# Redistribution of the vector engine's depthwise-convolution taps over the projection and attention stages, with line wrapping, two semaphore renames and an unused-constant removal

A Trainium2 kernel in raw Bass, reviewed for correctness before it was run.

## The reference

~~~python
import jax, jax.numpy as jnp
from jax import lax
import numpy as np
D_MODEL = 1024
BATCH = 1
SEQ = 512
DEPTH = 2
N_HEADS = 16
N_KV_HEADS = 2
HEAD_DIM = 64
GROUP = N_HEADS // N_KV_HEADS
ROT_DIM = HEAD_DIM // 4
ROPE_THETA = 500000.0
WINDOW = 128
BLOCK = 128
CONV_CH = D_MODEL // 2
CONV_WIDTH = 31
D_FF = -(-(8 * D_MODEL) // (3 * 256)) * 256
EPS = 1e-6
Q_W = N_HEADS * HEAD_DIM
KV_W = N_KV_HEADS * HEAD_DIM
IN_W = Q_W + 2 * KV_W + 2 * CONV_CH + 2 * D_MODEL
SPLITS = tuple(int(s) for s in np.cumsum([Q_W, KV_W, KV_W, CONV_CH, CONV_CH, D_MODEL])[:])
def rmsnorm(x, g):
    xf = x.astype(jnp.float32)
    y = xf * lax.rsqrt(jnp.mean(xf * xf, axis=-1, keepdims=True) + EPS)
    return (y * g.astype(jnp.float32)).astype(x.dtype)
def layernorm(x, g, b):
    xf = x.astype(jnp.float32)
    mu = jnp.mean(xf, axis=-1, keepdims=True)
    var = jnp.mean(jnp.square(xf - mu), axis=-1, keepdims=True)
    y = (xf - mu) * lax.rsqrt(var + EPS)
    return (y * g.astype(jnp.float32) + b.astype(jnp.float32)).astype(x.dtype)
def rope_tables(seq):
    inv_freq = ROPE_THETA ** (-jnp.arange(0, ROT_DIM, 2, dtype=jnp.float32) / ROT_DIM)
    ang = jnp.arange(seq, dtype=jnp.float32)[:, None] * inv_freq[None, :]
    return jnp.cos(ang), jnp.sin(ang)
def partial_rope(x, cos, sin):
    half = ROT_DIM // 2
    c = cos[None, :, None, :].astype(x.dtype)
    s = sin[None, :, None, :].astype(x.dtype)
    x1, x2, xp = x[..., :half], x[..., half:ROT_DIM], x[..., ROT_DIM:]
    return jnp.concatenate([x1 * c - x2 * s, x2 * c + x1 * s, xp], axis=-1)
def sliding_window_attention(q, k, v, sinks):
    B, T = q.shape[0], q.shape[1]
    nb = T // BLOCK
    qb = q.reshape(B, nb, BLOCK, N_KV_HEADS, GROUP, HEAD_DIM)
    def band(t):
        tp = jnp.pad(t, ((0, 0), (BLOCK, 0), (0, 0), (0, 0)))
        tp = tp.reshape(B, nb + 1, BLOCK, N_KV_HEADS, HEAD_DIM)
        return jnp.concatenate([tp[:, :-1], tp[:, 1:]], axis=2)
    kb, vb = band(k), band(v)
    scale = HEAD_DIM ** -0.5
    s = jnp.einsum('bnqkgd,bnskd->bnkgqs', qb, kb,
                   preferred_element_type=jnp.float32) * scale
    qi = jnp.arange(BLOCK)[:, None]
    sj = jnp.arange(2 * BLOCK)[None, :]
    rel = qi + BLOCK - sj
    kpos = jnp.arange(nb)[:, None, None] * BLOCK - BLOCK + sj
    mask = (rel >= 0) & (rel < WINDOW) & (kpos >= 0)
    s = jnp.where(mask[None, :, None, None], s, -jnp.inf)
    sink = sinks.astype(jnp.float32).reshape(N_KV_HEADS, GROUP)[None, None, :, :, None, None]
    m = jnp.maximum(jnp.max(s, axis=-1, keepdims=True), sink)
    p = jnp.exp(s - m)
    p = p / (jnp.sum(p, axis=-1, keepdims=True) + jnp.exp(sink - m))
    o = jnp.einsum('bnkgqs,bnskd->bnqkgd', p.astype(v.dtype), vb)
    return o.reshape(B, T, N_HEADS * HEAD_DIM)
def conformer_conv(u, ug, w_dw, b_dw, ln_g, ln_b, w_pw):
    a = u * jax.nn.sigmoid(ug)
    y = lax.conv_general_dilated(
        a, w_dw[:, None, :].astype(a.dtype), window_strides=(1,),
        padding=[(CONV_WIDTH - 1, 0)],
        dimension_numbers=('NWC', 'WIO', 'NWC'),
        feature_group_count=CONV_CH) + b_dw.astype(a.dtype)
    y = layernorm(y, ln_g, ln_b)
    y = jax.nn.silu(y)
    return jnp.einsum('btc,cd->btd', y, w_pw)
def first_inputs(seed: int = 0) -> dict:
    key = jax.random.key(seed)
    ks = jax.random.split(key, 16)
    f32 = jnp.float32
    def nrm(k, shape, scale):
        return jax.random.normal(k, shape, f32) * scale
    return {
        "x": nrm(ks[0], (BATCH, SEQ, D_MODEL), 1.0),
        "norm_mix": 1.0 + nrm(ks[1], (DEPTH, D_MODEL), 0.02),
        "w_in": nrm(ks[2], (DEPTH, D_MODEL, IN_W), D_MODEL ** -0.5),
        "q_norm": 1.0 + nrm(ks[3], (DEPTH, HEAD_DIM), 0.02),
        "k_norm": 1.0 + nrm(ks[4], (DEPTH, HEAD_DIM), 0.02),
        "sinks": nrm(ks[5], (DEPTH, N_HEADS), 0.5),
        "conv_w": nrm(ks[6], (DEPTH, CONV_WIDTH, CONV_CH), CONV_WIDTH ** -0.5),
        "conv_b": nrm(ks[7], (DEPTH, CONV_CH), 0.02),
        "conv_ln_g": 1.0 + nrm(ks[8], (DEPTH, CONV_CH), 0.02),
        "conv_ln_b": nrm(ks[9], (DEPTH, CONV_CH), 0.02),
        "w_conv_out": nrm(ks[10], (DEPTH, CONV_CH, D_MODEL), CONV_CH ** -0.5),
        "w_out": nrm(ks[11], (DEPTH, D_MODEL, D_MODEL), D_MODEL ** -0.5),
        "norm_ffn": 1.0 + nrm(ks[12], (DEPTH, D_MODEL), 0.02),
        "w_gate_up": nrm(ks[13], (DEPTH, D_MODEL, 2 * D_FF), D_MODEL ** -0.5),
        "w_down": nrm(ks[14], (DEPTH, D_FF, D_MODEL), D_FF ** -0.5),
    }
def first_block(x, norm_mix, w_in, q_norm, k_norm, sinks, conv_w, conv_b, conv_ln_g,
              conv_ln_b, w_conv_out, w_out, norm_ffn, w_gate_up, w_down):
    B, T = x.shape[0], x.shape[1]
    cos, sin = rope_tables(T)
    for l in range(DEPTH):
        h = rmsnorm(x, norm_mix[l])
        proj = jnp.einsum('btd,de->bte', h, w_in[l])
        q, k, v, u, ug, ga, gb = jnp.split(proj, SPLITS, axis=-1)
        q = q.reshape(B, T, N_HEADS, HEAD_DIM)
        k = k.reshape(B, T, N_KV_HEADS, HEAD_DIM)
        v = v.reshape(B, T, N_KV_HEADS, HEAD_DIM)
        q = partial_rope(rmsnorm(q, q_norm[l]), cos, sin)
        k = partial_rope(rmsnorm(k, k_norm[l]), cos, sin)
        a_out = sliding_window_attention(q, k, v, sinks[l])
        c_out = conformer_conv(u, ug, conv_w[l], conv_b[l], conv_ln_g[l],
                               conv_ln_b[l], w_conv_out[l])
        merged = jax.nn.sigmoid(ga) * a_out + jax.nn.sigmoid(gb) * c_out
        x = x + jnp.einsum('btd,de->bte', merged, w_out[l])
        h2 = rmsnorm(x, norm_ffn[l])
        gu = jnp.einsum('btd,df->btf', h2, w_gate_up[l])
        g, up = jnp.split(gu, 2, axis=-1)
        x = x + jnp.einsum('btf,fd->btd', jax.nn.silu(g) * up, w_down[l])
    return x
DEPTH_2 = 1
CHUNK = 128
RET_HEADS = 4
RET_DK = 128
RET_DV = 256
RET_QK_W = RET_HEADS * RET_DK
RET_V_W = RET_HEADS * RET_DV
SGU_GROUPS = 4
SGU_W = 1024
SGU_GW = SGU_W // SGU_GROUPS
D_FF_2 = 2816
CONV_W = 3
ROPE_BASE = 10000.0
IN_SPLITS = (RET_QK_W, RET_QK_W, RET_V_W, RET_V_W, SGU_W, SGU_W, D_MODEL, D_MODEL)
IN_W_2 = sum(IN_SPLITS)
def _rmsnorm(x, g):
    xf = x.astype(jnp.float32)
    y = xf * lax.rsqrt(jnp.mean(xf * xf, axis=-1, keepdims=True) + EPS)
    return (y * g.astype(jnp.float32)).astype(x.dtype)
def _layernorm(x, g=None, b=None):
    xf = x.astype(jnp.float32)
    mu = jnp.mean(xf, axis=-1, keepdims=True)
    var = jnp.mean(jnp.square(xf - mu), axis=-1, keepdims=True)
    y = (xf - mu) * lax.rsqrt(var + EPS)
    if g is not None:
        y = y * g.astype(jnp.float32) + b.astype(jnp.float32)
    return y.astype(x.dtype)
def _rotary(t):
    S, d = t.shape[1], t.shape[-1]
    half = d // 2
    inv_freq = 1.0 / (ROPE_BASE ** (jnp.arange(half, dtype=jnp.float32) / half))
    ang = jnp.arange(S, dtype=jnp.float32)[:, None] * inv_freq[None, :]
    cos = jnp.cos(ang)[None, :, None, :].astype(t.dtype)
    sin = jnp.sin(ang)[None, :, None, :].astype(t.dtype)
    t1, t2 = t[..., :half], t[..., half:]
    return jnp.concatenate([t1 * cos - t2 * sin, t1 * sin + t2 * cos], axis=-1)
def _to_chunks(t):
    B, S, H, d = t.shape
    return t.reshape(B, S // CHUNK, CHUNK, H, d).transpose(0, 3, 1, 2, 4)
def _from_chunks(t):
    B, H, N, C, d = t.shape
    return t.transpose(0, 2, 3, 1, 4).reshape(B, N * C, H, d)
def _retention_one_direction(q, k, v, log_gamma, strict):
    dt = q.dtype
    idx = jnp.arange(CHUNK, dtype=jnp.float32)
    diff = idx[:, None] - idx[None, :]
    mask = (diff > 0) if strict else (diff >= 0)
    lg = log_gamma[:, None, None]
    dmat = jnp.where(mask[None], jnp.exp(jnp.where(mask, diff, 0.0)[None] * lg), 0.0)
    s = jnp.einsum('bhncd,bhnmd->bhncm', q, k) * dmat[None, :, None].astype(dt)
    intra = jnp.einsum('bhncm,bhnme->bhnce', s, v)
    zeta = jnp.exp((CHUNK - 1.0 - idx)[None, :] * log_gamma[:, None]).astype(dt)
    xi = jnp.exp((idx + 1.0)[None, :] * log_gamma[:, None]).astype(dt)
    decay_c = jnp.exp(CHUNK * log_gamma).astype(dt)[None, :, None, None]
    kv = jnp.einsum('bhnmd,bhnme->nbhde', k, v * zeta[None, :, None, :, None])
    def step(state, kv_n):
        return decay_c * state + kv_n, state
    _, r_prev = lax.scan(step, jnp.zeros_like(kv[0]), kv)
    cross = jnp.einsum('bhncd,nbhde->bhnce', q * xi[None, :, None, :, None], r_prev)
    return intra + cross
def _retention_branch(q, k, v, g, ret_decay_logit, w_ret_o):
    B, S, _ = q.shape
    q = _rotary(q.reshape(B, S, RET_HEADS, RET_DK))
    k = _rotary(k.reshape(B, S, RET_HEADS, RET_DK)) * (RET_DK ** -0.5)
    v = v.reshape(B, S, RET_HEADS, RET_DV)
    log_gamma = jax.nn.log_sigmoid(ret_decay_logit.astype(jnp.float32))
    fwd = _retention_one_direction(_to_chunks(q), _to_chunks(k), _to_chunks(v), log_gamma[0], False)
    qb, kb, vb = (jnp.flip(t, axis=1) for t in (q, k, v))
    bwd = _retention_one_direction(_to_chunks(qb), _to_chunks(kb), _to_chunks(vb), log_gamma[1], True)
    o = _from_chunks(fwd) + jnp.flip(_from_chunks(bwd), axis=1)
    o = _layernorm(o).reshape(B, S, RET_V_W)
    return (o * jax.nn.silu(g)) @ w_ret_o
def _sgu_branch(u, sv, sgu_ln_g, sgu_ln_b, w_spatial, b_spatial, w_sgu_o):
    B, S, _ = u.shape
    u = jax.nn.gelu(u)
    sv = _layernorm(jax.nn.gelu(sv), sgu_ln_g, sgu_ln_b)
    svc = sv.reshape(B, S // CHUNK, CHUNK, SGU_GROUPS, SGU_GW)
    mixed = jnp.einsum('gpq,bnqgc->bnpgc', w_spatial, svc) + b_spatial.T[None, None, :, :, None]
    y = u * mixed.reshape(B, S, SGU_W)
    return y @ w_sgu_o
def _conv_gated_mlp(h, w_up, conv_w, conv_b, w_down):
    hid = h @ w_up
    c = hid.shape[-1]
    hid = lax.conv_general_dilated(
        hid, conv_w.reshape(CONV_W, 1, c), window_strides=(1,),
        padding=((CONV_W // 2, CONV_W // 2),),
        dimension_numbers=('NWC', 'WIO', 'NWC'), feature_group_count=c) + conv_b
    a, b = jnp.split(hid, 2, axis=-1)
    return (jax.nn.gelu(a) * b) @ w_down
def second_inputs(seed: int = 0) -> dict:
    key = jax.random.key(seed)
    ks = jax.random.split(key, 20)
    f32 = jnp.float32
    nrm = lambda k, shape, s: jax.random.normal(k, shape, f32) * s
    gamma0 = 1.0 - 2.0 ** (-5.0 - np.arange(RET_HEADS, dtype=np.float32))
    logit0 = jnp.asarray(np.log(gamma0) - np.log1p(-gamma0), f32)
    return {
        "x": nrm(ks[0], (BATCH, SEQ, D_MODEL), 1.0),
        "g_pre_mix": 1.0 + nrm(ks[1], (D_MODEL,), 0.05),
        "w_in": nrm(ks[2], (D_MODEL, IN_W_2), D_MODEL ** -0.5),
        "ret_decay_logit": logit0[None, :] + nrm(ks[3], (2, RET_HEADS), 0.1),
        "sgu_ln_g": 1.0 + nrm(ks[4], (SGU_W,), 0.05),
        "sgu_ln_b": nrm(ks[5], (SGU_W,), 0.02),
        "w_spatial": nrm(ks[6], (SGU_GROUPS, CHUNK, CHUNK), CHUNK ** -0.5),
        "b_spatial": nrm(ks[7], (SGU_GROUPS, CHUNK), 0.02),
        "w_ret_o": nrm(ks[8], (RET_V_W, D_MODEL), RET_V_W ** -0.5),
        "w_sgu_o": nrm(ks[9], (SGU_W, D_MODEL), SGU_W ** -0.5),
        "w_out": nrm(ks[10], (D_MODEL, D_MODEL), D_MODEL ** -0.5),
        "g_post_mix": 1.0 + nrm(ks[11], (D_MODEL,), 0.05),
        "g_pre_ffn": 1.0 + nrm(ks[12], (D_MODEL,), 0.05),
        "w_up": nrm(ks[13], (D_MODEL, 2 * D_FF_2), D_MODEL ** -0.5),
        "conv_w": nrm(ks[14], (CONV_W, 2 * D_FF_2), CONV_W ** -0.5),
        "conv_b": nrm(ks[15], (2 * D_FF_2,), 0.02),
        "w_down": nrm(ks[16], (D_FF_2, D_MODEL), D_FF_2 ** -0.5),
        "g_post_ffn": 1.0 + nrm(ks[17], (D_MODEL,), 0.05),
    }
def second_block(x, g_pre_mix, w_in, ret_decay_logit, sgu_ln_g, sgu_ln_b, w_spatial, b_spatial,
              w_ret_o, w_sgu_o, w_out, g_post_mix, g_pre_ffn, w_up, conv_w, conv_b, w_down,
              g_post_ffn):
    for _ in range(DEPTH_2):
        h = _rmsnorm(x, g_pre_mix)
        proj = h @ w_in
        q, k, v, g, u, sv, a_ret, a_sgu = jnp.split(proj, list(np.cumsum(IN_SPLITS)[:-1]), axis=-1)
        y_ret = _retention_branch(q, k, v, g, ret_decay_logit, w_ret_o)
        y_sgu = _sgu_branch(u, sv, sgu_ln_g, sgu_ln_b, w_spatial, b_spatial, w_sgu_o)
        merged = jax.nn.sigmoid(a_ret) * y_ret + jax.nn.sigmoid(a_sgu) * y_sgu
        x = x + _rmsnorm(merged @ w_out, g_post_mix)
        h2 = _rmsnorm(x, g_pre_ffn)
        x = x + _rmsnorm(_conv_gated_mlp(h2, w_up, conv_w, conv_b, w_down), g_post_ffn)
    return x
def setup_inputs(seed=0):
    out = dict(first_inputs(seed))
    for name, value in second_inputs(seed + 1).items():
        if name != "x":
            out[name + "_2"] = value
    return out
def reference(
    x, norm_mix, w_in, q_norm, k_norm, sinks, conv_w, conv_b, conv_ln_g, conv_ln_b, w_conv_out,
    w_out, norm_ffn, w_gate_up, w_down, g_pre_mix_2, w_in_2, ret_decay_logit_2, sgu_ln_g_2,
    sgu_ln_b_2, w_spatial_2, b_spatial_2, w_ret_o_2, w_sgu_o_2, w_out_2, g_post_mix_2,
    g_pre_ffn_2, w_up_2, conv_w_2, conv_b_2, w_down_2, g_post_ffn_2,
):
    x = first_block(
        x, norm_mix, w_in, q_norm, k_norm, sinks, conv_w, conv_b, conv_ln_g, conv_ln_b,
        w_conv_out, w_out, norm_ffn, w_gate_up, w_down,
    )
    return second_block(
        x, g_pre_mix_2, w_in_2, ret_decay_logit_2, sgu_ln_g_2, sgu_ln_b_2, w_spatial_2,
        b_spatial_2, w_ret_o_2, w_sgu_o_2, w_out_2, g_post_mix_2, g_pre_ffn_2, w_up_2, conv_w_2,
        conv_b_2, w_down_2, g_post_ffn_2,
    )
_drawn_inputs = setup_inputs
def setup_inputs(seed=0):
    import zlib
    import numpy as np
    out = dict(_drawn_inputs(seed))
    spreads = {}
    factors = {'norm_mix': 3.009,
     'q_norm': 8.0,
     'k_norm': 8.0,
     'sinks': 18.089,
     'conv_ln_g': 3.41,
     'conv_ln_b': 3.681,
     'sgu_ln_b_2': 20.338,
     'b_spatial_2': 19.359,
     'conv_b_2': 4.06,
     'sgu_ln_g_2': 5.611,
     'g_post_mix_2': 3.79,
     'g_pre_ffn_2': 3.029,
     'g_post_ffn_2': 4.334}
    for name, (base, spread) in spreads.items():
        noise = np.random.default_rng([zlib.crc32(name.encode()), seed]).standard_normal(out[name].shape)
        drawn = base * np.exp(spread * noise) if base else spread * noise
        out[name] = __import__('jax').numpy.asarray(drawn.astype(out[name].dtype))
    for name, factor in factors.items():
        out[name] = (out[name] * factor).astype(out[name].dtype)
    return out
~~~

## The kernel before

This version passed the check below.

Parts that the change does not touch are left out, as marked.

~~~python
from contextlib import ExitStack, contextmanager
import concourse.bass as bass
from concourse import mybir
import numpy as np
ALU = mybir.AluOpType
ACT = mybir.ActivationFunctionType
F32 = mybir.dt.float32
F32R = mybir.dt.float32r
AX_X = mybir.AxisListType.X
P = 128
D = 1024
T = 512
KT = D // P
TB = T // P
DEPTH = 2
HEADS, KV_HEADS, HD = 16, 2, 64
QT = HEADS * HD // P
CONV_CH, TAPS = 512, 31
CT = CONV_CH // P
PADW = T + TAPS - 1
FF = 2816
FT = FF // P
EPS = 1e-6
ROT = HD // 4
RH, DK, DV = 4, 128, 256
SGU_G = 4
DWIN = T + (TB - 1) * P
CH = 2048
HALF = FT // 2 * P
TAPS_U, TAPS_KV = (8, 8, 8, 8), 6
TAPS_ATT = (6, 5) + (QT - 2) * (4,) + (14, 6)
VT = CT - 1
assert sum(TAPS_U) + TAPS_KV + sum(TAPS_ATT) == VT * TAPS
TABLES_DURING = {0: (1, 2), 1: (3,)}
LN_EXP = "natural_log_exp_and_others"
L_UG, L_KV, L_QG, L_GB, L_CO, L_OUT, L_GU, L_DOWN = 4, 2, 8, 4, 2, 4, 22, 16
L_CHUNKS = L_UG + L_KV + L_QG + L_GB + L_CO + L_OUT + L_GU + L_DOWN
S_SV, S_U, S_SGU, S_RET, S_AR, S_RO, S_OUT, S_UP, S_DOWN = 4, 4, 8, 12, 4, 4, 4, 22, 16
L_MM = 102
S_CHUNKS = S_SV + S_U + S_SGU + S_RET + S_AR + S_RO + S_OUT + S_UP + S_DOWN
N_CHUNKS = DEPTH * L_CHUNKS + S_CHUNKS
C_ID, C_ONE, C_BD, C_ROT1, C_SEL, C_ROT2, C_MASK = 0, 128, 256, 384, 512, 768, 896
C_N = 1152
A_QN, A_KN, A_SINK, A_CW, A_CB, A_LG, A_LB, A_GF, A_GN = 0, 1, 2, 18, 142, 146, 150, 154, 162
A_N = 170
B_GP, B_GF, B_GO, B_DL, B_G0, B_CV = 0, 8, 16, 24, 32, 40
B_N = B_CV + 8 * FT
class Loops:
    def __init__(self, eng, name, strides):
        self.eng, self.name, self.strides, self.counts, self.n_loops = eng, name, strides, {}, 0
    def park(self, sem):
        self.eng.sem_inc(sem, 1)
    def count(self, sem):
        if sem.name not in self.counts:
            self.counts[sem.name] = Count(self.eng, sem)
# ... lines 56 to 86 left out
def program(nc, W, X, CONST, PARL, PARS, ROPE1, ROPE2, SGT, DIST, OUT, strides):
    with ExitStack() as ctx:
        def sb(name, shape, dt=F32):
            return ctx.enter_context(nc.sbuf_tensor(name, shape, dt))
# ... lines 91 to 114 left out
        def phase(*tensors):
            made = []
            with ExitStack() as inner:
                for name, shape, dt in tensors:
                    made.append(inner.enter_context(nc.sbuf_tensor(name, shape, dt)))
# ... lines 120 to 144 left out
            ("y_hi", [P, KT, T], F32R), ("y_lo", [P, KT, T], F32R))
        (msgu, og, dtab, rope2, rqh, rql, rkh, rkl, rvh, rvl, rph, rpl) = phase(
            ("msgu", [P, KT, T], F32), ("og", [P, KT, T], F32), ("decay", [P, RH, DWIN], F32),
            ("rope2", [P, 2, T], F32), ("rq_hi", [P, T], F32R), ("rq_lo", [P, T], F32R),
            ("rk_hi", [P, T], F32R), ("rk_lo", [P, T], F32R), ("rv_hi", [P, TB, DV], F32R),
            ("rv_lo", [P, TB, DV], F32R), ("rp_hi", [P, TB, T], F32R), ("rp_lo", [P, TB, T], F32R))
        _, _, dist = phase(("msgu_d", [P, KT, T], F32), ("og_d", [P, KT // 2, T], F32), ("dist", [P, 2, DWIN], F32))
        _, _, ogh, ogl, ar = phase(
            ("msgu_", [P, KT, T], F32), ("og_", [P, KT, T], F32), ("og_hi", [P, KT, T], F32R),
            ("og_lo", [P, KT, T], F32R), ("sig_ar", [P, KT, T], F32))
        z, = phase(("z", [P, KT, T], F32))
        def psum(name, shape):
            return ctx.enter_context(nc.psum_tensor(name, shape, F32))
        mm = [psum("mm0", [P, T]), psum("mm1", [P, T])]
        sp = [psum("sp0", [P, 4, 256]), psum("sp1", [P, 4, 256])]
        spf = [t[:, :, :].rearrange("p a b -> p (a b)") for t in sp]
        ob = psum("ob", [P, T])
        mi = psum("misc", [P, T])
        def sem(name):
            return ctx.enter_context(nc.semaphore(name))
        s_x0 = sem("first_tile_loaded")
        s_x1 = sem("x_loaded")
        s_cst = sem("constants_loaded")
        s_par = sem("params_loaded")
        s_tab = sem("tables_loaded")
        s_tab2 = sem("tables2_loaded")
        s_raw = [sem("raw_loaded0"), sem("raw_loaded1")]
        s_whi = sem("w_hi_ready")
        s_w = sem("w_ready")
        s_mm = sem("tile_ready")
        s_half = sem("half_done")
        s_mmf = sem("tile_taken")
        s_ms = sem("misc_ready")
        s_msf = sem("misc_taken")
        s_fn = sem("scalar_value")
        s_val = sem("vector_value")
        s_in = sem("in_ready")
        s_sub = sem("operand_ready")
        s_rot = sem("vector_to_pe")
        s_sqq = sem("head_squares")
        s_sq = sem("square_ready")
        s_sum = sem("square_added")
        s_zs = sem("sum_zeroed")
        s_zero = sem("padding_zeroed")
        s_q = sem("q_ready")
        s_kv = sem("kv_ready")
        s_s = sem("scores_ready")
        s_m = sem("max_ready")
        s_e = sem("exp_ready")
        s_p = sem("probs_ready")
# ... lines 195 to 218 left out
        LEAD = TAPS - 1
# ... lines 220 to 223 left out
        def col(t, c):
            return t[:, c:c + 1] if isinstance(c, int) else t[:, bass.ds(c, 1)]
        def r32(ap):
            return ap.bitcast(F32)
        block = ctx.enter_context(nc.Block())
        @block.sync
        def _(e):
            L = Loops(e, "sp", strides)
            w_free = L.count(s_w)
            def load(n, slot, cols=CH):
                e.wait_ge(s_w, w_free.next())
                e.dma_start(raw[:, slot, 0:cols],
                            W[bass.ds(n, 1), :, 0:cols].rearrange("a p c -> (a p) c")).then_inc(s_raw[slot], 16)
            def stage(n0, pairs, cols=(CH, CH)):
                with L.loop(0, pairs) as i:
                    for c in range(2):
# ... lines 240 to 246 left out
            with L.loop(0, DEPTH) as l:
                n = e.snap(l * L_CHUNKS)
                e.wait_ge(s_in, l * (2 * KT) + KT)
                e.dma_start(parl[:], PARL[bass.ds(l, 1)].rearrange("a p c -> (a p) c")).then_inc(s_par, 16)
                e.dma_start(rope1[:], ROPE1[:]).then_inc(s_par, 16)
                load(n + 2, 0)
# ... lines 253 to 262 left out
            for t, src in ((gtab, SGT[:, 0:D]), (btab, SGT[:, D:2 * D]), (bsp, sg[:, 0]), (wspr, sg[:, 1])):
                e.dma_start(t[:], src).then_inc(s_tab, 16)
            stage(n + 2, (S_SV + S_U + S_SGU) // 2 - 1)
            n += S_SV + S_U + S_SGU
            load(n, 0)
            load(n + 1, 1)
            e.wait_ge(s_mmf, DEPTH * L_MM + 16 + 8 + 8 + 16 + 2)
            e.dma_start(rope2[:], ROPE2[:]).then_inc(s_tab2, 16)
            e.dma_start(dist[:], DIST[:]).then_inc(s_tab2, 16)
            stage(n + 2, (S_RET + S_AR + S_RO + S_OUT + S_UP) // 2 - 1)
            stage(n + S_RET + S_AR + S_RO + S_OUT + S_UP, S_DOWN // 2, (HALF, HALF))
# ... lines 274 to 278 left out
        def _(e):
            L = Loops(e, "pool", strides)
# ... lines 281 to 302 left out
            def add_taps(j0, count):
                for j in range(j0, min(j0 + count, TAPS)):
                    e.wait_ge(s_tap, product.next())
                    if j == 0:
                        e.sem_inc(s_acc, summed.up())
# ... lines 308 to 311 left out
            with L.loop(0, DEPTH) as l:
# ... lines 313 to 315 left out
                for v in (vh, vl):
                    e.memset(r32(v[:, :, :, 0:64]), 0.0).then_inc(s_zero, zero.up())
                    e.memset(r32(v[:, :, :, 128:192]), 0.0).then_inc(s_zero, zero.up())
                newton()
# ... lines 320 to 329 left out
        def _(e):
            L = Loops(e, "act", strides)
# ... lines 332 to 657 left out
            inverse_root(tD[:], rstd[:])
            def gated_conv(m, c, cols=CH):
                tiles.skip(2)
                taken.skip(2)
# ... lines 662 to 689 left out
        def _(e):
            L = Loops(e, "dve", strides)
            whi_in, w_out, tiles, taken = L.count(s_whi), L.count(s_w), L.count(s_mm), L.count(s_mmf)
            misc, misc_taken, fn, val = L.count(s_ms), L.count(s_msf), L.count(s_fn), L.count(s_val)
            in_out, sub, rot, own = L.count(s_in), L.count(s_sub), L.count(s_rot), L.count(s_do)
            zs, zero, qo, kvo, scores = (L.count(s) for s in (s_zs, s_zero, s_q, s_kv, s_s))
            mxs, ex, probs, pthi, ptlo = (L.count(s) for s in (s_m, s_e, s_p, s_pth, s_ptl))
            root, ogs, summed = L.count(s_root), L.count(s_og), L.count(s_acc)
            summed.skip(1)
            o_in, o_taken, gate, gel, par = (L.count(s) for s in (s_o, s_of, s_ga, s_gel, s_par))
            fin = L.count(s_fin)
            e.sem_inc(s_w, 2)
            e.sem_inc(s_mmf, 2)
            e.sem_inc(s_msf, 1)
            e.sem_inc(s_do, 1)
            w_out.skip(2)
            taken.skip(2)
            own.skip(1)
            misc_taken.skip(1)
            tiles.skip(1)
            TT, TS, STT = e.tensor_tensor, e.tensor_scalar, e.scalar_tensor_tensor
            def step(ins):
                ins.then_inc(s_do, own.up())
                e.wait_ge(s_do, own.now())
            def prep(slot, cols=CH):
                e.wait_ge(s_whi, whi_in.next())
                TT(wlo[:, slot, 0:cols], raw[:, slot, 0:cols], r32(whi[:, slot, 0:cols]), ALU.subtract).then_inc(s_w, w_out.up())
            def take(dst, bank, op_in=None):
                e.wait_ge(s_mm, tiles.next())
                TT(dst, mm[bank][:], rstd[:] if op_in is None else op_in, ALU.mult).then_inc(s_mmf, taken.up())
            def mean_square(n, dst):
                e.wait_ge(s_ms, misc.next())
                TS(dst, mi[:], 1.0 / n, EPS, ALU.mult, ALU.add).then_inc(s_msf, misc_taken.up())
            def input_norm(dst, zero=True):
                mean_square(D, dst)
                if zero:
                    e.memset(ssum[:], 0.0).then_inc(s_zs, zs.up())
                e.wait_ge(s_fn, fn.next())
            def lo(dst, src, hi_, out=None):
                e.wait_ge(s_fn, fn.next())
                told = out or sub
                TT(dst, src, r32(hi_), ALU.subtract).then_inc(told.sem, told.up())
            def in_lo(m, g):
                e.wait_ge(s_fn, fn.next())
                STT(tile(xl, m), tile(x, m), g, r32(tile(xh, m)), ALU.mult, ALU.subtract).then_inc(s_in, in_out.up())
            e.memset(ssum[:], 0.0).then_inc(s_zs, zs.up())
            e.wait_ge(s_x0, 32)
            prep(0)
            for k in range(KT):
                in_lo(k, pars[:, B_G0 + k:B_G0 + k + 1])
            prep(1)
# ... lines 741 to 748 left out
            def convolve(count):
                for t, j in taps[at[0]:at[0] + count]:
                    w = parl[:, A_CW + t * TAPS + j:A_CW + t * TAPS + j + 1]
                    a = apad[:, t, j:j + T]
                    if j == 0:
                        TS(y[:, t, :], a, w, parl[:, A_CB + t:A_CB + t + 1], ALU.mult, ALU.add).then_inc(s_do, own.up())
                    else:
                        e.wait_ge(s_do, own.now(own.n - tapped[t]))
                        STT(y[:, t, :], a, w, y[:, t, :], ALU.mult, ALU.add).then_inc(s_do, own.up())
                    tapped[t] = own.n
                at[0] += count
            with L.loop(0, DEPTH) as l:
# ... lines 761 to 764 left out
                for c in range(L_UG):
                    if c == 0:
                        e.wait_ge(s_do, own.now())
                    take(tA[:, 0:T], 0)
                    take(tB[:, 0:T], 1)
                    prep(c % 2, CH if c < L_UG - L_KV else CH // 2)
                    e.wait_ge(s_fn, fn.next())
                    e.wait_ge(s_mmf, taken.now())
                    TT(apad[:, c, LEAD:PADW], tA[:, 0:T], tC[:], ALU.mult).then_inc(s_do, own.up())
                    e.wait_ge(s_do, own.now())
                    convolve(TAPS_U[c])
                kraw = pr[:, 0, 0:2, :].rearrange("p a b -> p (a b)")
                krot = pr[:, 0, 2:4, :].rearrange("p a b -> p (a b)")
                vval = pr[:, 1, 0:2, :].rearrange("p a b -> p (a b)")
                e.wait_ge(s_mm, tiles.next())
                e.tensor_copy(kraw, mm[0][:]).then_inc(s_mmf, taken.up())
                prep(0)
                take(vval, 1)
                e.wait_ge(s_ms, misc.next())
                step(STT(tB[:, 0:T], ems[:], HD * EPS, mi[:], ALU.mult, ALU.add))
                TS(tB[:, 0:T], tB[:, 0:T], 1.0 / HD, None, ALU.mult).then_inc(s_msf, misc_taken.up())
                convolve(TAPS_KV)
                e.wait_ge(s_root, root.next())
                STT(kraw, kraw, parl[:, A_KN:A_KN + 1], tC[:], ALU.mult, ALU.mult).then_inc(s_rot, rot.up())
                before = (4,) * QT + (8, TAPS_ATT[QT + 1])
                for c in range(QT + 2):
                    if c < QT:
                        e.wait_ge(s_ms, misc.next())
                        STT(tB[:, 0:T], ems[:], HD * EPS, mi[:], ALU.mult, ALU.add).then_inc(s_msf, misc_taken.up())
                    if c == 0:
                        e.wait_ge(s_rot, rot.now())
                        step(TT(krot, kraw, rope1[:, 0, :], ALU.mult))
                        e.wait_ge(s_ms, misc.next())
                        TT(tD[:], mi[:], rope1[:, 1, :], ALU.mult).then_inc(s_msf, misc_taken.up())
                        e.wait_ge(s_msf, misc_taken.now())
                        TT(krot, krot, tD[:], ALU.add).then_inc(s_rot, rot.up())
                        e.wait_ge(s_rot, rot.now())
                        prep(1)
                    if c >= 2:
                        for h in range(2):
                            e.wait_ge(s_pth, pthi.next())
                            TT(ptl[:, h, :], spf[h][:, 0:896], r32(pth[:, h, :]), ALU.subtract).then_inc(s_ptl, ptlo.up())
                    if c < QT:
                        convolve(before[c])
                        e.wait_ge(s_root, root.next())
                        tiles.skip(1)
                        if c:
                            e.wait_ge(s_q, qo.now())
                        STT(tD[:], mm[0][:], parl[:, A_QN:A_QN + 1], tC[:], ALU.mult, ALU.mult).then_inc(s_mmf, taken.up())
                        if c == 0:
                            scores.skip(2)
                            kf = (t[:, :, :].rearrange("p a t -> p (a t)") for t in (kl, kh))
                            lo(next(kf), spf[0], next(kf), kvo)
                            lo(vl[:, :, :, 64:128], spf[1][:, 0:T].rearrange("p (b k d) -> p b k d", b=TB, k=2),
                               vh[:, :, :, 64:128], kvo)
                        e.wait_ge(s_mmf, taken.now())
                        TT(tB[:, 0:T], tD[:], rope1[:, 0, :], ALU.mult).then_inc(s_do, own.up())
                        take(ga[:, c, :], 1)
                    else:
                        for d in range(2):
                            take(gb[2 * (c - QT) + d], d)
                            if d == 0:
                                convolve(before[c])
                    if c >= 2:
                        e.wait_ge(s_o, o_in.next())
                        e.wait_ge(s_ga, gate.next())
                        TT(ga[:, c - 2, :], ob[:], ga[:, c - 2, :], ALU.mult).then_inc(s_of, o_taken.up())
                    if 1 <= c <= QT:
                        for h in range(2):
                            e.wait_ge(s_s, scores.next())
                            L.park(s_idle)
                            head = 2 * (c - 1) + h
                            for n in range(TB):
# ... lines 838 to 851 left out
                    for h in range(2):
                        if 1 <= c <= QT:
# ... lines 854 to 857 left out
                            for n in range(TB):
                                p = pr[:, h, n, (P if n == 0 else 0):256]
                                last = TS(p, p, rl[:, 4 * h + n:4 * h + n + 1], None, ALU.mult)
                            last.then_inc(s_p, probs.up())
                    convolve(TAPS_ATT[c] - before[c])
                    if c < QT:
# ... lines 864 to 876 left out
                for t in range(CT):
                    TT(y[:, t, :], y[:, t, :], tB[:, 0:T], ALU.subtract).then_inc(s_val, val.up())
                e.wait_ge(s_fn, fn.next(4))
                step(TT(tA[:, 0:T], tA[:, 0:T], tC[:], ALU.add))
# ... lines 881 to 906 left out
                with L.loop(0, L_OUT // 2) as i:
                    for c in range(2):
                        for d in range(2):
                            m = i * 4 + (2 * c + d)
                            e.wait_ge(s_mm, tiles.next())
                            TT(tile(x, m), mm[d][:], tile(x, m), ALU.add).then_inc(s_mmf, taken.up())
                            in_lo(m, col(parl, m + A_GF))
                            if d:
                                prep(c)
                input_norm(tD[:])
                L.park(s_idle)
                def gated(m, c, cols=CH):
                    take(tA[:, 0:T], 0)
                    take(tB[:, 0:T], 1)
# ... lines 921 to 929 left out
                gated(FT - 1, 1, HALF)
                def down(m, d, cols=HALF):
                    prep(0, cols)
                    e.wait_ge(s_mm, tiles.next())
                    TT(tile(x, m), mm[d][:], tile(x, m), ALU.add).then_inc(s_mmf, taken.up())
                    in_lo(m, col(parl, m + A_GN))
                    prep(1, cols)
# ... lines 937 to 955 left out
            step(TS(tmp, logit, 0.0, None, ALU.min))
            STT(lg[:], pz, -2.0, tmp, ALU.mult, ALU.add).then_inc(s_do, own.up())
            mean_square(D, tD[:])
            e.wait_ge(s_o, o_in.next())
# ... lines 960 to 962 left out
            with L.loop(0, S_SV // 2) as i:
                for c in range(2):
                    for b in range(TB):
                        e.wait_ge(s_mm, tiles.next())
                        TS(sv[:, b, bass.ds(i * 512 + c * 256, 256)], mm[b % 2][:, 0:256],
                           rt[:, b:b + 1], None, ALU.mult).then_inc(s_mmf, taken.up())
                    prep(c)
            e.wait_ge(s_tab, 64)
            lo(wspl[:], wspr[:], wsph[:])
            e.wait_ge(s_gel, gel.next(4 * S_SV))
            for c in range(TB):
                e.bn_stats(st[:, 0, :], sv[:, c, 0:512]).then_inc(s_do, own.up())
                step(e.bn_stats(st[:, 1, :], sv[:, c, 512:1024]))
                step(e.bn_aggr(mv[:, c, :], st[:, :, :].rearrange("p a b -> p (a b)")))
            TS(mv[:, :, 1:2], mv[:, :, 1:2], EPS, None, ALU.add).then_inc(s_val, val.up())
            e.wait_ge(s_fn, fn.next())
            for c in range(S_U):
                step(TS(sv[:, c, :], sv[:, c, :], mv[:, c, 0:1], mv[:, c, 1:2], ALU.subtract, ALU.mult))
                step(TT(sv[:, c, :], sv[:, c, :], gtab[:], ALU.mult))
                TT(sv[:, c, :], sv[:, c, :], btab[:], ALU.add).then_inc(s_val, val.up())
                take(us[:, 2 * c, :], 0)
                if c:
                    fn.skip(2)
                lo(svl[:, c, :], sv[:, c, :], svh[:, c, :])
                take(us[:, 2 * c + 1, :], 1)
                prep(c % 2)
            e.wait_ge(s_fn, fn.next(2))
            for ct in range(KT):
                e.wait_ge(s_mm, tiles.next())
                bias = bsp[:, ct // 2, :].rearrange("p (a q) -> p a q", a=1).broadcast_to([P, TB, P])
                TT(tA[:, 0:T].rearrange("p (a q) -> p a q", a=TB),
                                mm[ct % 2][:].rearrange("p (a q) -> p a q", a=TB), bias, ALU.add).then_inc(s_mmf, taken.up())
                e.wait_ge(s_mmf, taken.now())
                TT(tD[:], tA[:, 0:T], us[:, ct, :], ALU.mult).then_inc(s_val, val.up())
                lo(yl[:, ct, :], tD[:], yh[:, ct, :])
            with L.loop(0, S_SGU // 2) as i:
                take(tA[:, 0:T], 0)
                take(tB[:, 0:T], 1)
                prep(0)
                e.wait_ge(s_fn, fn.next(2))
                for d in range(2):
                    take(tile(msgu, i * 2 + d), d, (tA, tB)[d][:, 0:T])
                prep(1)
            def decay_table(h):
                step(TS(dtab[:, h, :], dist[:, 0, :], lg[:, h:h + 1], None, ALU.mult))
                STT(dtab[:, h, :], dist[:, 1, :], lg[:, RH + h:RH + h + 1], dtab[:, h, :],
                    ALU.mult, ALU.add).then_inc(s_val, val.up())
                fn.skip(1)
            e.wait_ge(s_tab2, 32)
            decay_table(0)
            def v_take(b):
                e.wait_ge(s_mm, tiles.next())
                vt = sq[:, b // 2, DV * (b % 2):DV * (b % 2) + DV]
                TS(vt, mm[b % 2][:, 0:DV], rt[:, b:b + 1], None, ALU.mult).then_inc(s_mmf, taken.up())
                lo(rvl[:, b, :], vt, rvh[:, b, :])
            def rotate(src, scale, dst_hi, dst_lo):
                STT(tC[:], src[:, 0:T], scale, rope2[:, 0, :], ALU.mult, ALU.mult).then_inc(s_do, own.up())
                e.wait_ge(s_ms, misc.next())
                STT(tD[:], mi[:], scale, rope2[:, 1, :], ALU.mult, ALU.mult).then_inc(s_msf, misc_taken.up())
                e.wait_ge(s_msf, misc_taken.now())
                TT(tC[:], tC[:], tD[:], ALU.add).then_inc(s_val, val.up())
                lo(dst_lo[:], tC[:], dst_hi[:], qo)
            def centre():
                e.wait_ge(s_ms, misc.next())
                TS(sq[:, 1, :], mi[:], 1.0 / DV, None, ALU.mult).then_inc(s_msf, misc_taken.up())
                e.wait_ge(s_msf, misc_taken.now())
                TT(tC[:], tC[:], sq[:, 1, :], ALU.subtract).then_inc(s_val, val.up())
                TT(tD[:], tD[:], sq[:, 1, :], ALU.subtract).then_inc(s_val, val.up())
                e.wait_ge(s_fn, fn.next(2))
                TT(sq[:, 0, :], sq[:, 0, :], sq[:, 1, :], ALU.add).then_inc(s_rot, rot.up())
# ... lines 1033 to 1100 left out
            with L.loop(0, S_OUT // 2) as i:
                for c in range(2):
                    for d in range(2):
                        e.wait_ge(s_mm, tiles.next())
                        e.tensor_copy(tile(z, i * 4 + (2 * c + d)), mm[d][:]).then_inc(s_mmf, taken.up())
                    prep(c)
            e.wait_ge(s_mmf, taken.now())
# ... lines 1108 to 1120 left out
            input_norm(tD[:])
            def gated_conv(m, b0, c, cols=CH):
                for hf, src, dst in ((0, tA, tC), (4, tB, tD)):
                    take(src[:, 1:T + 1], hf // 4)
# ... lines 1125 to 1128 left out
                    if hf:
                        last.then_inc(s_do, own.up())
                    else:
                        last.then_inc(s_val, val.up())
                e.wait_ge(s_do, own.now())
                e.wait_ge(s_fn, fn.next())
# ... lines 1135 to 1143 left out
            def down2(m, d, more=True):
                if more:
                    prep(0, HALF)
                e.wait_ge(s_mm, tiles.next())
                e.tensor_copy(tile(z2, m), mm[d][:]).then_inc(s_mmf, taken.up())
                if more:
                    prep(1, HALF)
# ... lines 1151 to 1164 left out
        def _(e):
            L = Loops(e, "pe", strides)
# ... lines 1167 to 1174 left out
            MM = e.matmul
            def mm3(out, ah, al, bh, bl, first, last, **kw):
                MM(out, ah, bh, start=first, stop=False, **kw)
                MM(out, ah, bl, start=False, stop=False, **kw)
                return MM(out, al, bh, start=False, stop=last, **kw)
            def product(bank, slot, at, hi_, lo_, ks, ready=None, first=True, last=True):
                for j, k in enumerate(ks):
                    if ready is not None:
                        e.wait_ge(ready.sem, ready.next())
                    a = slice((at + j) * P, (at + j + 1) * P)
                    ins = mm3(mm[bank][:], whi[:, slot, a], wlo[:, slot, a], hi_[:, k, :], lo_[:, k, :],
                              first and j == 0, last and j == len(ks) - 1)
                return ins
            def out_tile(bank, slot, at, hi_, lo_, n_k, ready=None):
                e.wait_ge(s_mmf, taken.next())
                product(bank, slot, at, hi_, lo_, range(n_k), ready).then_inc(s_mm, tiles.up())
            def small(lhs, rhs, src=None):
                if src is not None:
                    e.wait_ge(src.sem, src.next())
                e.wait_ge(s_msf, misc_taken.next())
                MM(mi[:], lhs, rhs, start=True, stop=True).then_inc(s_ms, misc.up())
            def token_sums():
                e.wait_ge(s_cst, 16)
                e.wait_ge(s_sum, added.next(KT))
                small(ones, ssum[:])
            def pair(hi_, lo_, ready=None, norm=False):
                for c in range(2):
                    e.wait_ge(s_w, w_in.next())
                    for d in range(2):
                        out_tile(d, c, KT * d, hi_, lo_, KT, ready if c == d == 0 else None)
                        if norm and c == d == 0:
                            token_sums()
            def down():
                def two(ready):
                    for d in range(2):
                        e.wait_ge(s_w, w_in.next())
                        e.wait_ge(s_mmf, taken.next())
                        product(d, 0, 0, acth, actl, range(FT // 2), None if d else ready, last=False).then_inc(s_half, half.up())
                        e.wait_ge(s_w, w_in.next())
                        product(d, 1, 0, acth, actl, range(FT // 2, FT), None if d else ready, first=False).then_inc(s_mm, tiles.up())
                two(sub)
                with L.loop(1, KT // 2):
                    two(None)
            def attend(s, h):
                a = slice(64 * h, 64 * h + 64)
                for n in range(TB):
                    k0 = max(n - 1, 0) * P
                    qs = slice(n * P, (n + 1) * P)
                    ks = slice(k0, (n + 1) * P)
                    ins = mm3(sp[h][:, n, (P if n == 0 else 0):256], qh[a, s % 2, qs], ql[a, s % 2, qs],
                              kh[a, s // 4, ks], kl[a, s // 4, ks], True, True)
                ins.then_inc(s_s, scores.up())
            def turn(h):
                e.wait_ge(s_p, probs.next())
                for j in range(TB):
                    ins = e.transpose(spf[h][:, 256 * j:256 * j + P], pr[:, h, j, P:256], ident)
                    if j + 1 < TB:
                        ins = e.transpose(spf[h][:, 256 * j + P:256 * j + 256], pr[:, h, j + 1, 0:P], ident)
                ins.then_inc(s_pt, pt.up())
            def weigh(s):
                e.wait_ge(s_ptl, ptlo.next(2))
                for h in range(2):
                    for j in range(TB):
                        n = 2 * P if j + 1 < TB else P
                        v = slice(64 - 64 * h, 192 - 64 * h)
                        cs = slice(256 * j, 256 * j + n)
                        ins = mm3(ob[:, j * P:j * P + n], vh[:, j, s // 4, v], vl[:, j, s // 4, v],
                                  pth[:, h, cs], ptl[:, h, cs], h == j == 0, h == 1 and j == TB - 1,
                                  skip_group_check=True)
                ins.then_inc(s_o, o_out.up())
            with L.loop(0, DEPTH) as l:
                pair(xh, xl, inp, norm=True)
                with L.loop(1, L_UG // 2):
                    pair(xh, xl)
                e.wait_ge(s_w, w_in.next())
                out_tile(0, 0, 0, xh, xl, KT)
                e.wait_ge(s_w, w_in.next())
                out_tile(1, 1, 0, xh, xl, KT)
                small(bd, sq[:, 1, :], sqq)
                for c in range(QT + 2):
                    e.wait_ge(s_w, w_in.next())
                    out_tile(0, c % 2, 0, xh, xl, KT)
                    if c >= 2:
# ... lines 1258 to 1264 left out
                    if c == 0:
                        e.wait_ge(s_rot, rot.next())
                        for kv in range(2):
                            sel = cst[:, C_SEL + kv * P:C_SEL + (kv + 1) * P]
                            ins = MM(spf[0][:, kv * T:(kv + 1) * T], sel,
                                     pr[:, 0, 2:4, :].rearrange("p a b -> p (a b)"), start=True, stop=True)
                        ins.then_inc(s_s, scores.up())
                        for b in range(TB):
                            ins = e.transpose(spf[1][:, b * P:(b + 1) * P],
                                              pr[:, 1, b // 2, (b % 2) * P:(b % 2) * P + P], ident)
                        ins.then_inc(s_s, scores.up())
                    if c >= 2:
                        weigh(c - 2)
# ... lines 1278 to 1283 left out
                    if c < QT:
                        e.wait_ge(s_mmf, taken.now(-1))
                        small(rot1, tD[:])
                e.wait_ge(s_w, w_in.next())
                out_tile(0, 0, 0, xh, xl, KT)
                out_tile(1, 0, KT, xh, xl, KT)
                small(ones, tA[:, 0:T], rot)
                e.wait_ge(s_w, w_in.next())
                out_tile(0, 1, 0, xh, xl, KT)
                small(ones, tA[:, 0:T], rot)
                out_tile(1, 1, KT, xh, xl, KT)
                for m in range(KT):
                    if m % 4 == 0:
                        e.wait_ge(s_w, w_in.next())
                    out_tile(m % 2, m // 4, CT * (m % 4), cvh, cvl, CT, None if m else sub)
                pair(mh, ml, sub)
# ... lines 1300 to 1304 left out
                down()
            def token_major(slot, bank, b, ready=None):
                e.wait_ge(s_mmf, taken.next())
                ts = slice(b * P, (b + 1) * P)
                for k in range(KT):
                    if ready is not None:
                        e.wait_ge(ready.sem, ready.next())
                    ws = slice(256 * k, 256 * k + 256)
                    ins = mm3(mm[bank][:, 0:256], xh[:, k, ts], xl[:, k, ts], whi[:, slot, ws], wlo[:, slot, ws],
                              k == 0, k == KT - 1)
                ins.then_inc(s_mm, tiles.up())
            e.wait_ge(s_w, w_in.next())
            token_major(0, 0, 0, inp)
            token_sums()
            for b in range(TB):
                ins = MM(ob[:, b:b + 1], ssum[:, b * P:(b + 1) * P], ones[:, 0:1], start=True, stop=True)
            ins.then_inc(s_o, o_out.up())
            for b in range(1, TB):
                token_major(0, b % 2, b)
            e.wait_ge(s_w, w_in.next())
            for b in range(TB):
                token_major(1, b % 2, b)
            with L.loop(1, S_SV // 2):
                for c in range(2):
                    e.wait_ge(s_w, w_in.next())
                    for b in range(TB):
                        token_major(c, b % 2, b)
# ... lines 1332 to 1334 left out
            for ct in range(KT):
                e.wait_ge(s_mmf, taken.next())
                for n in range(TB):
                    ins = mm3(mm[ct % 2][:, n * P:(n + 1) * P], svh[:, n, ct * P:(ct + 1) * P],
                              svl[:, n, ct * P:(ct + 1) * P], wsph[:, ct // 2, :], wspl[:, ct // 2, :], True, True)
                ins.then_inc(s_mm, tiles.up())
            def gate_and_out(ready):
                e.wait_ge(s_w, w_in.next())
                out_tile(0, 0, 0, xh, xl, KT)
                out_tile(1, 0, KT, xh, xl, KT)
                e.wait_ge(s_w, w_in.next())
                out_tile(0, 1, 0, yh, yl, KT, ready)
                out_tile(1, 1, KT, yh, yl, KT)
# ... lines 1348 to 1350 left out
            def retain(hd):
                h = hd % 2
                e.wait_ge(s_w, w_in.next())
                out_tile(0, h, 0, xh, xl, KT)
                if hd:
                    small(ones, sq[:, 0, :], rot)
                out_tile(1, h, KT, xh, xl, KT)
                if hd:
                    small(ones, sq[:, 0, :], rot)
                e.wait_ge(s_w, w_in.next())
                token_major(1 - h, 0, 0)
                small(rot2, tA[:, 0:T])
# ... lines 1363 to 1435 left out
def kernel(**inputs):
# ... lines 1437 to 1439 left out
    W = np.zeros((N_CHUNKS, P, CH), np.float32)
# ... lines 1441 to 1467 left out
    for l in range(DEPTH):
# ... lines 1469 to 1482 left out
        p[:, A_QN] = np.tile(a["q_norm"][l], 2)
        p[:, A_KN] = np.tile(a["k_norm"][l], 2)
# ... lines 1485 to 1528 left out
    for _ in range(2):
        nc = bacc.Bacc("TRN2", target_bir_lowering=False, num_devices=1)
        args = [nc.dram_tensor(f"in_{n}_dram", v.shape, F32, kind="ExternalInput").ap() for n, v in arrays.items()]
        args.append(nc.dram_tensor("out_0_dram", (P, KT, T), F32, kind="ExternalOutput").ap())
# ... lines 1533 to 1537 left out
~~~

## The change

The first block's 31-tap depthwise convolution runs on the vector engine in small portions, placed where that engine would otherwise wait for matmuls. The change moves four taps into the u/ug stage (nine per tile instead of eight), takes one tap from each of six middle attention trips, and gives two more to the last trip. The total stays at 93 taps over three channel tiles. The rest is tidying: long statements are wrapped, two table semaphores get clearer names, and the `AX_X` alias is dropped.

~~~diff
--- before.py
+++ after.py
@@ -5,9 +5,8 @@
 ALU = mybir.AluOpType
 ACT = mybir.ActivationFunctionType
 F32 = mybir.dt.float32
 F32R = mybir.dt.float32r
-AX_X = mybir.AxisListType.X
 P = 128
 D = 1024
 T = 512
 KT = D // P
@@ -26,10 +25,10 @@
 SGU_G = 4
 DWIN = T + (TB - 1) * P
 CH = 2048
 HALF = FT // 2 * P
-TAPS_U, TAPS_KV = (8, 8, 8, 8), 6
-TAPS_ATT = (6, 5) + (QT - 2) * (4,) + (14, 6)
+TAPS_U, TAPS_KV = (9, 9, 9, 9), 6
+TAPS_ATT = (6, 5) + (QT - 2) * (3,) + (14, 8)
 VT = CT - 1
 assert sum(TAPS_U) + TAPS_KV + sum(TAPS_ATT) == VT * TAPS
 TABLES_DURING = {0: (1, 2), 1: (3,)}
 LN_EXP = "natural_log_exp_and_others"
@@ -165,10 +164,10 @@
         s_x0 = sem("first_tile_loaded")
         s_x1 = sem("x_loaded")
         s_cst = sem("constants_loaded")
         s_par = sem("params_loaded")
-        s_tab = sem("tables_loaded")
-        s_tab2 = sem("tables2_loaded")
+        s_tab = sem("sgu_tables_loaded")
+        s_tab2 = sem("ret_tables_loaded")
         s_raw = [sem("raw_loaded0"), sem("raw_loaded1")]
         s_whi = sem("w_hi_ready")
         s_w = sem("w_ready")
         s_mm = sem("tile_ready")
@@ -712,9 +711,10 @@
                 ins.then_inc(s_do, own.up())
                 e.wait_ge(s_do, own.now())
             def prep(slot, cols=CH):
                 e.wait_ge(s_whi, whi_in.next())
-                TT(wlo[:, slot, 0:cols], raw[:, slot, 0:cols], r32(whi[:, slot, 0:cols]), ALU.subtract).then_inc(s_w, w_out.up())
+                TT(wlo[:, slot, 0:cols], raw[:, slot, 0:cols], r32(whi[:, slot, 0:cols]),
+                   ALU.subtract).then_inc(s_w, w_out.up())
             def take(dst, bank, op_in=None):
                 e.wait_ge(s_mm, tiles.next())
                 TT(dst, mm[bank][:], rstd[:] if op_in is None else op_in, ALU.mult).then_inc(s_mmf, taken.up())
             def mean_square(n, dst):
@@ -785,9 +785,9 @@
                 TS(tB[:, 0:T], tB[:, 0:T], 1.0 / HD, None, ALU.mult).then_inc(s_msf, misc_taken.up())
                 convolve(TAPS_KV)
                 e.wait_ge(s_root, root.next())
                 STT(kraw, kraw, parl[:, A_KN:A_KN + 1], tC[:], ALU.mult, ALU.mult).then_inc(s_rot, rot.up())
-                before = (4,) * QT + (8, TAPS_ATT[QT + 1])
+                before = (3,) * QT + (8, TAPS_ATT[QT + 1])
                 for c in range(QT + 2):
                     if c < QT:
                         e.wait_ge(s_ms, misc.next())
                         STT(tB[:, 0:T], ems[:], HD * EPS, mi[:], ALU.mult, ALU.add).then_inc(s_msf, misc_taken.up())
@@ -802,16 +802,18 @@
                         prep(1)
                     if c >= 2:
                         for h in range(2):
                             e.wait_ge(s_pth, pthi.next())
-                            TT(ptl[:, h, :], spf[h][:, 0:896], r32(pth[:, h, :]), ALU.subtract).then_inc(s_ptl, ptlo.up())
+                            TT(ptl[:, h, :], spf[h][:, 0:896], r32(pth[:, h, :]),
+                               ALU.subtract).then_inc(s_ptl, ptlo.up())
                     if c < QT:
                         convolve(before[c])
                         e.wait_ge(s_root, root.next())
                         tiles.skip(1)
                         if c:
                             e.wait_ge(s_q, qo.now())
-                        STT(tD[:], mm[0][:], parl[:, A_QN:A_QN + 1], tC[:], ALU.mult, ALU.mult).then_inc(s_mmf, taken.up())
+                        STT(tD[:], mm[0][:], parl[:, A_QN:A_QN + 1], tC[:],
+                            ALU.mult, ALU.mult).then_inc(s_mmf, taken.up())
                         if c == 0:
                             scores.skip(2)
                             kf = (t[:, :, :].rearrange("p a t -> p (a t)") for t in (kl, kh))
                             lo(next(kf), spf[0], next(kf), kvo)
@@ -990,9 +992,10 @@
             for ct in range(KT):
                 e.wait_ge(s_mm, tiles.next())
                 bias = bsp[:, ct // 2, :].rearrange("p (a q) -> p a q", a=1).broadcast_to([P, TB, P])
                 TT(tA[:, 0:T].rearrange("p (a q) -> p a q", a=TB),
-                                mm[ct % 2][:].rearrange("p (a q) -> p a q", a=TB), bias, ALU.add).then_inc(s_mmf, taken.up())
+                   mm[ct % 2][:].rearrange("p (a q) -> p a q", a=TB), bias,
+                   ALU.add).then_inc(s_mmf, taken.up())
                 e.wait_ge(s_mmf, taken.now())
                 TT(tD[:], tA[:, 0:T], us[:, ct, :], ALU.mult).then_inc(s_val, val.up())
                 lo(yl[:, ct, :], tD[:], yh[:, ct, :])
             with L.loop(0, S_SGU // 2) as i:
@@ -1208,11 +1211,13 @@
                 def two(ready):
                     for d in range(2):
                         e.wait_ge(s_w, w_in.next())
                         e.wait_ge(s_mmf, taken.next())
-                        product(d, 0, 0, acth, actl, range(FT // 2), None if d else ready, last=False).then_inc(s_half, half.up())
+                        ins = product(d, 0, 0, acth, actl, range(FT // 2), None if d else ready, last=False)
+                        ins.then_inc(s_half, half.up())
                         e.wait_ge(s_w, w_in.next())
-                        product(d, 1, 0, acth, actl, range(FT // 2, FT), None if d else ready, first=False).then_inc(s_mm, tiles.up())
+                        ins = product(d, 1, 0, acth, actl, range(FT // 2, FT), None if d else ready, first=False)
+                        ins.then_inc(s_mm, tiles.up())
                 two(sub)
                 with L.loop(1, KT // 2):
                     two(None)
             def attend(s, h):
~~~

## The check

The check is the build for the chip, then a run in the instruction-level simulator with its race detector on. The run must end, and the outputs must be finite and agree with the reference within bounds. The ways it can end:

A. it passes
B. a data race: two accesses to the same memory (SBUF, PSUM or DRAM) that nothing orders, a PSUM bank conflict among them
C. a semaphore race: a wait that different increments can meet, or an increment or clear that is not ordered with a wait and can change what the wait sees
D. deadlock or hang: instructions wait on each other for ever, whether the build finds the cycle, the simulator stops, or the run times out
E. NaN or inf turns up in an output or on the way
F. wrong values: finite, but they differ from the reference by more than the check allows
G. a read of memory that was never written or still holds another tile's data, or an access out of bounds
H. the build refuses the kernel: no space, an operand or instruction that the hardware rules do not allow, or a check of the builder such as low-precision accumulation
I. the chip stops the program with an error

## The review, before the run

**Tap totals.** `QT` is 8 and `VT` is 3, so 93 taps are due. The new split is 4·9 = 36, plus 6, plus 6+5+6·3+14+8 = 51, which totals 93. The module's assert holds.

**Split inside the attention loop.** `before` becomes 3 for c = 0..7, 8 for c = 8, and 8 for c = 9.
- The tail call `convolve(TAPS_ATT[c] - before[c])` gets 3, 2, 0 (six times), 6, 0. It used to get 2, 1, 0 (six times), 6, 0.
- No count is negative, which would move `at[0]` backwards.
- No call site changes between empty and non-empty, so no wait that a neighbour might rely on disappears with an empty call.
- All 93 taps are issued before the layernorm that follows the loop.

**Availability of `apad`.** This is the doubtful place, because the lines that build `taps` are not shown. Tile c is written by `TT(apad[:, c, LEAD:PADW], ...)`. The wait `e.wait_ge(s_do, own.now())` follows, and then `convolve(TAPS_U[c])`.
- In tile-major order, c = 0 runs tile 0 taps 0–8, c = 1 runs 9–17, and c = 2 runs 18–26. Trip c = 3 runs tile 0 taps 27–30 and tile 1 taps 0–4.
- If tiles 1 and 2 alternate after tile 0, c = 3 takes indices 27–35 and touches tiles 0, 1 and 2. All of them are written by then.
- Only a list that puts tile 1 before index 9, or tile 2 before index 18, would break. That needs an order tied to the old eight.

**Accumulation into `y`.** Each tap after the first waits with `own.now(own.n - tapped[t])`, which is computed from the emitted sequence and so follows the new placement. The j = 0 tap writes without reading `y`.
- In tile-major order, tile 1 still starts in u trip 3 and tile 2 still starts in attention trip 5, now as the first tap of that call.
- The operations around that call keep their own waits on `s_pth`, `s_root` and `s_q`.
- The order of j within a tile is set by the list, not by the portion sizes, so the rounding should be unchanged.

**Semaphore counts.** `s_do` still receives 93 tap increments per layer, and the counters are rebuilt from the emitted code. No shown line of another engine waits on `s_do`. The order of DVE waits on `s_mm`, `s_ms`, `s_pth`, `s_o` and `s_fn` is unchanged, as are the releases on `s_mmf` and `s_msf`. Moving taps, which wait only on the engine's own earlier work, adds no cycle. At c = 9 eight taps run between the two `take` calls. PE may wait longer for bank 1, but the release still arrives.

**PSUM.** The taps touch only `apad`, `y` and `parl`, all in SBUF. Bank access order does not change.

**tA, tB, tC, tD.** The taps use none of them. The next u trip overwrites `tA` only after the product's wait on `s_do`.

**Pool's share.** The fourth tile goes through `add_taps` and `s_tap`. Neither the visible pool code nor the assert ties it to these tuples.

**Down projection.** `ins = product(...)` followed by `ins.then_inc(s_half, half.up())` attaches the increment to the same last matmul. The same holds for `s_mm`, and `start`/`stop` are unchanged.

**Wrapped statements.** `prep`, the `ptl` subtraction, the `tD` product and the bias add keep identical operands and increments.

**Renamed semaphores.** `counts` is keyed by `sem.name`, but the objects `s_tab` and `s_tab2` are shared by all users. The thresholds 64 (four loads) and 32 (two loads) still match. Neither new name collides with a visible one.

**`AX_X`.** No shown line uses it. A leftover use in the hidden max code would stop the build with a name error. This is the second doubtful point.

The place that deserves least trust is the unseen construction of `taps` against the new `TAPS_U`. Both natural orders leave it safe.

A 86%, B 2%, C 1%, D 1%, E 1%, F 2%, G 2%, H 5%, I 0%.

Forecast: A

## The result

The version passed the check.

## Which parts matter

Each of these was run through the same check:

- the change without its part at lines 30 to 170 (from `TAPS_U, TAPS_KV = (8, 8, 8, 8), 6`) of the kernel before: passed the check
- the change without its part at lines 716 to 716 (from `TT(wlo[:, slot, 0:cols], raw[:, slot, 0:cols], r32(whi[:, slot, 0:cols`) of the kernel before: passed the check
- the change without its part at lines 994 to 1214 (from `mm[ct % 2][:].rearrange("p (a q) -> p a q", a=TB), bias, ALU.add).then`) of the kernel before: passed the check

## Why

The version passed, and all three runs with a part left out passed as well. No run shown isolates a fault, so the explanation rests on counting taps and reading what orders them.

**Tap totals.** Three vector-engine tiles of 31 taps need 93. The new tuples give 4·9 + 6 + (6 + 5 + 6·3 + 14 + 8) = 36 + 6 + 51 = 93, and `assert sum(TAPS_U) + TAPS_KV + sum(TAPS_ATT) == VT * TAPS` checks this at import.

**The split inside an attention trip.** Each trip issues `convolve(before[c])` and later `convolve(TAPS_ATT[c] - before[c])`. With `before = (3,) * QT + (8, TAPS_ATT[QT + 1])` the tail counts are 3, 2, six zeros, 6 and 0, so none is negative.

The run without the part at lines 30 to 170 kept the new `before` with the old tuples. Its tails were 3, 2, six ones, 6 and 0, and it passed. In each of those six trips, one tap may therefore stand in the second portion.

The opposite mix is the small slip that would hurt: new tuples with the old `(4,) * QT`.
- The middle tails become −1, the slice is empty, and `at[0] += count` steps back by one.
- Indices 56, 59, 62, 65, 68 and 71 would each be issued twice.
- The assert would still hold, and any repeated tap with j above 0 would be added to `y` twice, giving finite wrong values (not run).

**`apad` before its taps.** Each u trip writes one tile with `TT(apad[:, c, LEAD:PADW], ...)`, waits with `e.wait_ge(s_do, own.now())`, and only then calls `convolve(TAPS_U[c])`. Trips 0 to 3 take indices 0–8, 9–17, 18–26 and 27–35.

A list that takes all 31 taps of tile 0 first is safe on this point. The bound did tighten: tile 1 may now first appear at index 9 instead of 8, and tile 2 at 18 instead of 16. A list placing them at the old bounds would have read a tile before its write (not run).

**The running sum in `y`.** Every tap with j above 0 waits on `own.now(own.n - tapped[t])`, the completion of the previous tap of the same tile. That value comes from the emitted order, so it follows the taps to their new places. The Trainium skill's page "VectorE: DVE Perf Modes" says that program order alone does not make a read after a write safe on this engine. Dropping the wait when moving taps would leave the sum unordered (not run).

**Other engines.** The taps touch only `apad`, `y` and `parl`. They wait only on the vector engine's own `s_do`, and the order of its waits on `s_mm`, `s_ms` and `s_fn` is unchanged. Moving them can delay a release on `s_mmf` but cannot close a cycle. In trip 9 the eight taps between the two `take` calls, six before the change, come after the first release and delay the second and what follows it.

**The tidying.** In `two`, `ins = product(...)` followed by `ins.then_inc(s_half, half.up())` attaches the increment to the same final matmul. The original forms at lines 716 and 994 to 1214 also passed, so those rewrites are neutral. The first left-out run also kept the old names of `s_tab` and `s_tab2`, and passed. Building and running without `AX_X` shows that nothing reached needed it.

**Not settled.** The list `taps` is built in code not printed, so its exact order is inferred only as far as the pass requires. No run shows whether the new placement is faster.

## On a chip

The pass says nothing about time on the chip, and saving idle vector-engine time is the purpose of moving the taps; no timing is shown. The Trainium skill's page "VectorE: DVE Perf Modes" also reports a trn2 bug in which high-rate semaphore increments from one engine can deadlock another; each tap carries `.then_inc(s_do, own.up())`, and whether this kernel comes near that condition was not run.

## The review in hindsight

The forecast of A was right. Two counts decided it: the tail counts "3, 2, 0 (six times), 6, 0" with the remark that a negative one "would move `at[0]` backwards", and the index ranges per u trip set against the trip that writes each tile of `apad`.

It placed its least trust in the construction of `taps` against the new `TAPS_U`. It stated the exact condition for failure there: "a list that puts tile 1 before index 9, or tile 2 before index 18". It then tested two natural orders against that condition, which was the right way to bound code it could not read.

It noted that the accumulation wait is computed from the emitted sequence, which closes the race question for the sum in `y` without needing the old positions. The 5% on H for a leftover use of `AX_X` was a fair reserve, and the build removed the doubt. No real flaw appears. Its argument for the rewritten statements, that operands and increments are unchanged, agrees with the two runs that restored some of them.

## What to carry to other kernels

When work is redistributed over stages through several tuples, check the total and also every difference between paired tuples, because a sum assert cannot see a negative portion. Moving work earlier tightens the bound on when its inputs must exist, so recompute the first index that may touch each tile. For a running sum on the vector engine, confirm that each step still waits for the previous step's semaphore value after the move, since program order alone does not protect it.
